# A change to a kernel

A Trainium2 kernel in raw Bass. Each change is traced through the code before it is run; then its result is given, and at the end why.

## The inputs

From the reference program:

~~~python
D_MODEL = 1024
BATCH = 1
SEQ = 128
DEPTH = 1
DEC_BATCH = 1
DEC_SEQ = 1024
PAST_LEN = 128
GRID_W = 64
ML_HEADS = 4
ML_DK = 128
ML_DV = 128
ML_WIDTH = ML_HEADS * ML_DV
HG_HEADS = 4
HG_DK = 128
HG_DV = 128
HG_WIDTH = HG_HEADS * HG_DV
AT_HEADS = 8
AT_KV_HEADS = 2
AT_GROUP = AT_HEADS // AT_KV_HEADS
AT_HD = 64
AT_WIDTH = AT_HEADS * AT_HD
N_BRANCH = 3
BRANCH_W = ML_WIDTH
FFN_HIDDEN = -(-8 * D_MODEL // (3 * 256)) * 256
CHUNK = 64
Q_BLOCK = 128
ROPE_THETA = 10000.0
EPS = 1e-6
IN_SIZES = (ML_HEADS * ML_DK, ML_HEADS * ML_DK, ML_WIDTH, ML_WIDTH, 2 * 2 * ML_HEADS,
            HG_HEADS * HG_DK, 2 * HG_HEADS * HG_DK, HG_WIDTH, HG_WIDTH,
            AT_HEADS * AT_HD, AT_KV_HEADS * AT_HD, AT_KV_HEADS * AT_HD, N_BRANCH * D_MODEL)
IN_COLS = 2 * ML_HEADS * ML_DK + 2 * ML_WIDTH + 4 * ML_HEADS + 3 * HG_HEADS * HG_DK + 2 * HG_WIDTH + (AT_HEADS + 2 * AT_KV_HEADS) * AT_HD + N_BRANCH * D_MODEL
~~~

The reference program's inputs, by name, type and shape:

~~~text
x_prompt: float32 [1, 128, 1024]
x_sample: float32 [1, 1024, 1024]
c: float32 [1, 1024]
cache_k: float32 [1, 1, 128, 2, 64]
cache_v: float32 [1, 1, 128, 2, 64]
state_ml_C: float32 [1, 1, 2, 4, 128, 128]
state_ml_n: float32 [1, 1, 2, 4, 128]
state_ml_m: float32 [1, 1, 2, 4]
state_hg_S: float32 [1, 1, 2, 4, 128, 128]
c_ctx: float32 [1024]
w_ada: float32 [1, 1024, 6144]
b_ada: float32 [1, 6144]
norm1_g: float32 [1, 1024]
norm2_g: float32 [1, 1024]
w_in: float32 [1, 1024, 8464]
ml_gate_b: float32 [1, 2, 2, 4]
ml_norm_g: float32 [1, 512]
hg_lb_logits: float32 [1, 2, 512]
hg_norm_g: float32 [1, 512]
q_norm_g: float32 [1, 64]
k_norm_g: float32 [1, 64]
w_branch: float32 [1, 3, 512, 1024]
w_out: float32 [1, 1024, 1024]
w_ffn_in: float32 [1, 1024, 5632]
w_ffn_out: float32 [1, 2816, 1024]
final_g: float32 [1024]
~~~

## The kernel

This version passes the check below. Parts that the changes do not touch are left out, as marked.

~~~python
from contextlib import ExitStack
import concourse.bass as bass
import numpy as np
from concourse import mybir
F32 = mybir.dt.float32
F32R = mybir.dt.float32r
I32 = mybir.dt.int32
BF16 = mybir.dt.bfloat16
ALU = mybir.AluOpType
ACT = mybir.ActivationFunctionType
AX = mybir.AxisListType
P = 128
D = 1024
KD = D // P
CTX, LAT = 128, 1024
T = CTX + LAT
NT = T // P
TH = T // 3
HT = T // 2
AW = HT + 64
# ... lines 21 to 28 left out
NP = NH // 2
# ... lines 30 to 44 left out
def three_passes(pe, out, lhs, rhs, first, last, onto=False):
    for n, (a, b) in enumerate(HL):
        mm = pe.matmul(out, lhs[a], rhs[b], start=first and n == 0, stop=last and n == 2, skip_group_check=onto)
    return mm
# ... lines 49 to 59 left out
    def sb(self, name, shape, dt=F32):
        return self.stack.enter_context(self.nc.sbuf_tensor(f"{self.tag}_{name}", shape, dt))
# ... lines 62 to 67 left out
class Chain:
    def __init__(self, eng, sem):
        self.eng, self.sem, self.n = eng, sem, 0
        self.i, self.per, self.base = None, 0, 0
    def __call__(self, ins):
        ins.then_inc(self.sem, 1)
        self.n += 1
        self.eng.wait_ge(self.sem, self.value())
# ... lines 76 to 92 left out
def columns(v, link, g, cols, n, done, lo=0, hi=KD):
    b0 = 24 * n
    cols = cols.rearrange("p (t v) -> p t v", v=2)
    shift, scale = slice(lo, hi), slice(KD + lo, KD + hi)
# ... lines 97 to 100 left out
    v.tensor_tensor(g.mod[:, 2 * n + 1, lo:hi, :], cols[:, shift, :], wide(g.vcol[:, b0 + lo:b0 + hi]), ALU.add).then_inc(done, 1)
def front(nc, g):
    io, ps = g.io, g.ps
# ... lines 104 to 108 left out
    with Phase(nc, "prj") as ph:
# ... lines 110 to 122 left out
        junk = stage[:, 1024:2048]
        mg = ph.sb("mg", [P, NT, 2, GR])
        rows = ph.sb("rows", [80, P])
        sig = ph.sb("sig", [P, 16])
        ss, ms, rstd, half = (ph.sb(n, [P, NT]) for n in ("ss", "ms", "rstd", "half"))
# ... lines 128 to 181 left out
        def _(sp):
# ... lines 183 to 196 left out
            for src in (io["b_ada"], io["norm1_g"], io["norm2_g"], io["c_ctx"], io["c"]):
                n = src.shape[0] // P
                sp.dma_start(rows[at:at + n, :], src.rearrange("(r c) -> r c", c=P)).then_inc(rows_in, 16)
# ... lines 200 to 213 left out
            for b in range(1, NB):
# ... lines 215 to 224 left out
                if b == 5:
# ... lines 226 to 236 left out
                    with nc.allow_non_contiguous_dma(reason="a few small columns"):
                        for d in range(2):
                            sp.dma_start(g.decay_dram[:, d, :], dec[32 * d:32 * d + HEADS, :]).then_inc(gout, 16)
                            sp.dma_start(g.outs["ml_m"][:, d:d + 1], ctx_m[32 * d:32 * d + HEADS, :]).then_inc(gout, 16)
# ... lines 241 to 247 left out
        def _(gp):
            gp.memset(g.ident[:], 0.0).then_inc(pool, 1)
            gp.memset(half[:], -0.5).then_inc(pool, 1)
# ... lines 251 to 255 left out
            for n, (t0, nt) in enumerate(GROUPS):
                gp.wait_ge(squared, t0 + nt)
                gp.tensor_scalar(ms[:, t0:t0 + nt], ss[:, t0:t0 + nt], 1.0 / D, EPS, ALU.mult, ALU.add).then_inc(pool, 1)
                gp.wait_ge(pool, 3 + n)
                gp.tensor_tensor(rstd[:, t0:t0 + nt], ms[:, t0:t0 + nt], half[:, t0:t0 + nt], ALU.pow).then_inc(rstd_done, 1)
# ... lines 261 to 266 left out
        def _(pe):
            def turn(n):
# ... lines 269 to 272 left out
                if gi_ == 2:
                    bank = 4 + n % 2
# ... lines 275 to 278 left out
                else:
                    bank = n % 4
# ... lines 281 to 300 left out
            def tile(b, i):
# ... lines 302 to 304 left out
                bank = n % 6
# ... lines 306 to 344 left out
            pe.transpose(VCOL, rows[:], g.ident[0:80, 0:80]).then_inc(vcol_mm, 1)
# ... lines 346 to 418 left out
        def _(act):
            def square(i):
                if i:
                    act.wait_ge(squared, i)
                act.activation(junk, xt[:, i, :], ACT.Square, accum_out=ss[:, i:i + 1]).then_inc(squared, 1)
# ... lines 424 to 427 left out
            def modulate(n, k):
# ... lines 429 to 437 left out
                act.activation(full[:, k, at], x, ACT.Identity,
                               bias=g.mod[:, 1, k, who:who + 1], scale=g.mod[:, 0, k, who:who + 1]).then_inc(h_full, 1)
# ... lines 440 to 447 left out
            def put_tok(b, i):
                n = NT * b + i
                slot = n % 6
                bank = BANK0[i] if b == 0 else (n - NT) % 6
# ... lines 452 to 461 left out
                act.activation(tst[slot][:, 0:width], ps[:, bank, 0:width], FN[b]).then_inc(t_ev, 1)
# ... lines 463 to 497 left out
            for b in range(1, TB):
                if b not in BLOCKS:
                    hi(b + 1)
                for i in range(NT):
# ... lines 502 to 504 left out
                    if b == 1 and i == 7:
                        act.wait_ge(absd, 1)
                        act.activation(cum, cum, ACT.Exp, scale=-1.0).then_inc(lns, 1)
# ... lines 508 to 529 left out
        def _(v):
# ... lines 531 to 538 left out
            def scale(n):
                t0, nt = GROUPS[n]
                v.wait_ge(rstd_done, n + 1)
                for i in range(t0, t0 + nt):
                    v.tensor_scalar(xt[:, i, :], xt[:, i, :], rstd[:, i:i + 1], None, ALU.mult).then_inc(xs_done, 1)
# ... lines 544 to 655 left out
class Fill:
    def __init__(self, nc, hs, g, rows):
        sb = lambda name, shape, dt=F32: hs.enter_context(nc.sbuf_tensor(f"fill_{name}", shape, dt))
# ... lines 659 to 674 left out
        self.hi, self.lo, self.mm, self.ev = (sem(n) for n in ("hi", "lo", "mm", "ev"))
        self.g, self.rows, self.count = g, rows, len(rows)
        self.tiles = self.count + 2
        self.at = {"PE": 0, "ACT": 0, "DVE": 0, "SP": 0}
        self.pending = None
    def _next(self, who, n, most):
        lo = self.at[who]
        self.at[who] = min(lo + n, most)
        return range(lo, self.at[who])
    def bank(self, u):
# ... lines 685 to 701 left out
    def half(self, pe, b):
# ... lines 703 to 727 left out
    def store(self, act, n):
        for u in self._next("ACT", n, 3 * self.count):
# ... lines 730 to 733 left out
            act.activation(self.stage[t], self.g.ps[:, self.bank(u), 0:TH], ACT.Copy).then_inc(self.ev, 1)
# ... lines 735 to 747 left out
def mlstm(nc, g):
    io, ps = g.io, g.ps
    V1 = DK + 1
    SC, TR, CA, CB, YT, CT = range(6)
    OUT = (4, 0, 4)
    with Phase(nc, "mls") as ph:
# ... lines 754 to 764 left out
        cols = ph.sb("cols", [P, NT, 4])
# ... lines 766 to 768 left out
        sq = ph.sb("sq", [P, 3, P])
        ss, ms, rstd, half = (ph.sb(n, [P, NT]) for n in ("ss", "ms", "rstd", "half"))
# ... lines 771 to 773 left out
        sem = {n: ph.sem(n) for n in ("const", "r6", "wsl", "mol", "mask", "misc", "cols", "dx", "wsx", "qw", "smm", "pw",
# ... lines 775 to 780 left out
        def _(sp):
            gate = lambda h, lo, hi: g.gate_dram[h, lo:hi, :].rearrange("r t -> (r t)")
            def early(h):
# ... lines 784 to 788 left out
                for dst, src in ((ub[s][:].rearrange("p d t -> p (d t)"), gate(h, 0, 2).partition_broadcast(P)),
# ... lines 790 to 794 left out
                    sp.dma_start(dst, src).then_inc(loaded[s], 16)
# ... lines 796 to 820 left out
        def _(gp):
            for s in range(2):
                gp.memset(va[s][:, :, DK:V1], 1.0).then_inc(sem["const"], 1)
            gp.memset(half[:], -0.5).then_inc(sem["const"], 1)
# ... lines 825 to 832 left out
            for h in range(HEADS):
# ... lines 834 to 836 left out
                for d in range(2):
                    gp.dma_start(g.outs["ml_s"][d, h * P:h * P + P, :], st[:, d, 0, :]).then_inc(sem["cout"], 16)
                gp.wait_ge(sem["ms"], h + 1)
                gp.tensor_tensor(rstd[:], ms[:], half[:], ALU.pow).then_inc(sem["rstd"], 1)
            gp.wait_ge(sem["cout"], 32 * HEADS)
        @block.tensor
        def _(pe):
# ... lines 844 to 868 left out
            def out(h, n):
# ... lines 870 to 872 left out
                for d in range(2):
                    for j in range(3):
                        t = 3 * n + j
                        c = slice(t * P, t * P + P)
                        to = ps[:, OUT[n] + d, j * V1:j * V1 + V1]
# ... lines 878 to 881 left out
            def work(h):
# ... lines 883 to 904 left out
                pe.wait_ge(sem["cols"], 3 * h + 2)
# ... lines 906 to 924 left out
        def _(act):
            def columns_of(h):
# ... lines 927 to 929 left out
                act.activation(acol[:], c6[:, :, 0:2], ACT.Copy).then_inc(sem["cols"], 1)
                act.activation(cols[:], c6[:, :, 2:6], ACT.Exp).then_inc(sem["cols"], 1)
# ... lines 932 to 934 left out
                act.activation(decb[s][:], decb[s][:], ACT.Exp).then_inc(sem["cols"], 1)
                act.wait_ge(sem["cols"], 3 * h + 1)
# ... lines 937 to 946 left out
            def work(h):
# ... lines 948 to 955 left out
                for n in groups:
# ... lines 957 to 959 left out
                    act.activation(sq[:], y[:, 3 * n:3 * n + 3, :], ACT.Square).then_inc(sem["sq"], 1)
# ... lines 961 to 963 left out
                act.activation(ms[:], ss[:], ACT.Copy, bias=EPS, scale=1.0 / DK).then_inc(sem["ms"], 1)
# ... lines 965 to 972 left out
                act.activation(yt[:].rearrange("p (a n) -> p a n", a=3), ps[:, CA:CA + 3, 0:TH], ACT.Copy,
                               scale=gn[s][:, 0:1]).then_inc(sem["yte"], 1)
# ... lines 975 to 985 left out
        def _(v):
            link = Chain(v, sem["dve"])
            QS = DK ** -0.5
            def work(h):
                s = h % 2
                for n in groups:
# ... lines 992 to 997 left out
                    if n == 0:
                        v.wait_ge(sem["cols"], 3 * h + 3)
# ... lines 1000 to 1037 left out
                for n in groups:
# ... lines 1039 to 1051 left out
                    v.wait_ge(sem["sq"], 3 * h + n + 1)
                    if h and n == 0:
                        v.wait_ge(sem["ms"], h)
                    v.tensor_reduce(ss[:, three], sq[:], AX.X, ALU.add).then_inc(sem["ss"], 1)
                fill.split(v, 2)
                v.wait_ge(sem["rstd"], h + 1)
# ... lines 1058 to 1065 left out
def hgrn(nc, g):
    io, ps = g.io, g.ps
    LEVELS = 8
    OUT = (4, 5, 6)
    with Phase(nc, "hgr") as ph:
# ... lines 1071 to 1082 left out
        sq = tot[1][:, 0, 0:TH].rearrange("p (j c) -> p j c", j=3)
        ss, ms, rstd, half = (ph.sb(n, [P, NT]) for n in ("ss", "ms", "rstd", "half"))
# ... lines 1085 to 1096 left out
        def _(sp):
            def load(h):
# ... lines 1099 to 1102 left out
                for dst, src in ((q[s][:], g.feat_dram[(h + R_HQ) * P:(h + R_HQ) * P + P, :]),
# ... lines 1104 to 1107 left out
                    sp.dma_start(dst, src).then_inc(loaded[s], 16)
# ... lines 1109 to 1129 left out
        def _(gp):
            gp.memset(half[:], -0.5).then_inc(sem["const"], 1)
            gp.memset(ad[:], 0.0).then_inc(sem["const"], 1)
            for h in range(HEADS):
# ... lines 1134 to 1138 left out
                for d in range(2):
                    gp.dma_start(g.outs["hg_s"][d, h * P:h * P + P, :], st[:, d, 0, :]).then_inc(sem["cout"], 16)
                for n in range(3):
                    three = slice(3 * n, 3 * n + 3)
                    gp.wait_ge(sem["ms"], 3 * h + n + 1)
                    gp.tensor_tensor(rstd[:, three], ms[:, three], half[:, three], ALU.pow).then_inc(sem["rstd"], 1)
            gp.wait_ge(sem["cout"], 32 * HEADS)
        @block.tensor
        def _(pe):
            def level(h, l, dirs=(0, 1)):
                s = h % 2
                for d in dirs:
                    bank = 2 * (l % 2) + d
# ... lines 1152 to 1171 left out
            def work(h):
# ... lines 1173 to 1191 left out
                for d in range(2):
# ... lines 1193 to 1198 left out
                    for t in range(NT):
                        bank, col = 2 + 2 * d + t // 5, t % 5 * 64
# ... lines 1201 to 1263 left out
        def _(act):
            def retain(h):
# ... lines 1266 to 1268 left out
                act.activation(kp[:], hf[:], ACT.Sigmoid, scale=-1.0).then_inc(sem["gates"], 1)
                act.activation(tot[0][:], hf[:], ACT.Sigmoid).then_inc(sem["gates"], 1)
            def work(h):
                s = h % 2
                fill.store(act, 5)
                for d in range(2):
                    act.wait_ge(sem["lmm"], 16 * h + 12 + d + 1)
                    kb, qb = far_order(d)
                    for half_ in range(2):
                        at, to = 64 * half_ + 32 * kb, 64 * half_ + 32 * qb
# ... lines 1279 to 1282 left out
                for d in range(2):
                    act.wait_ge(sem["lmm"], 16 * h + 14 + d + 1)
                    kb, qb = far_order(d)
                    rows, to = slice(64 * kb, 64 * kb + 64), slice(64 * qb, 64 * qb + 64)
# ... lines 1287 to 1303 left out
                for n in range(3):
                    act.wait_ge(sem["omm"], 3 * h + n + 1)
                    act.activation(sq.rearrange("p j c -> p (j c)"), ps[:, OUT[n], 0:TH], ACT.Square).then_inc(sem["sq"], 1)
                    act.wait_ge(sem["ss"], 3 * h + n + 1)
                    act.activation(ms[:, 3 * n:3 * n + 3], ss[:, 3 * n:3 * n + 3], ACT.Copy, bias=EPS, scale=1.0 / DK
                                   ).then_inc(sem["ms"], 1)
# ... lines 1310 to 1327 left out
        def _(v):
# ... lines 1329 to 1337 left out
            def work(h):
# ... lines 1339 to 1395 left out
                for n in range(3):
                    three = slice(3 * n, 3 * n + 3)
                    v.wait_ge(sem["sq"], 3 * h + n + 1)
                    if h:
                        v.wait_ge(sem["ms"], 3 * h - 2 + n)
                    v.tensor_reduce(ss[:, three], sq, AX.X, ALU.add).then_inc(sem["ss"], 1)
# ... lines 1402 to 1405 left out
                for n in range(3):
                    three = slice(3 * n, 3 * n + 3)
                    v.wait_ge(sem["rstd"], 3 * h + n + 1)
# ... lines 1409 to 1422 left out
def attention(nc, g):
    io, ps = g.io, g.ps
# ... lines 1425 to 1430 left out
    with Phase(nc, "att") as ph:
# ... lines 1432 to 1468 left out
        use = lambda i, k: 2 + 5 * i + k
        branch_unit = lambda u: (4 * (u // 12) + u % 4, u % 12 // 4)
        @block.sync
        def _(sp):
# ... lines 1473 to 1479 left out
            with nc.allow_non_contiguous_dma(reason="rows of 64 values"):
# ... lines 1481 to 1488 left out
                for kv in range(KV):
                    src = g.tok_dram[:, C_AV + kv * HD:C_AV + kv * HD + HD]
                    sp.dma_start(va[:, 0:8, kv, 0:HD], src[CTX:T, :].rearrange("(t p) v -> p t v", p=P)).then_inc(sem["kv"], 16)
                    sp.dma_start(va[:, 9, kv, 0:HD], src[0:CTX, :]).then_inc(sem["kv"], 16)
# ... lines 1493 to 1496 left out
            sp.dma_start(g.outs["k"], kn[:, 0].rearrange("p h d -> p (h d)")).then_inc(sem["kout"], 16)
            sp.dma_start(g.outs["v"], g.tok_dram[0:CTX, C_AV:C_AV + KV * HD]).then_inc(sem["kout"], 16)
# ... lines 1499 to 1509 left out
        def _(gp):
# ... lines 1511 to 1514 left out
            gp.tensor_tensor(krs[:], kms[:], khalf[:], ALU.pow).then_inc(sem["kpow"], 1)
            gp.wait_ge(sem["qd"], 3)
            gp.tensor_tensor(qrs[:], qms[:], khalf[:, 0:AH], ALU.pow).then_inc(sem["qpow"], 1)
            def rope(n):
                gp.wait_ge(sem["qd"], 4 * n + 4 + 3)
                gp.tensor_tensor(qrs[:], qms[:], khalf[:, 0:AH], ALU.pow).then_inc(sem["qpow"], 1)
# ... lines 1521 to 1543 left out
        def _(pe):
# ... lines 1545 to 1569 left out
            for part in range(2):
                rows = (P, H1)[part]
# ... lines 1572 to 1588 left out
            for c in range(AH):
                kv, at = c // G, slice(c % G * P, c % G * P + P)
# ... lines 1591 to 1620 left out
            def scores(n, kv, j):
                pe.wait_ge(sem["ex"], 9 * n + j + 1)
                out, at = ps[:, ST + j % 3, :], slice(j * P, j * P + P)
# ... lines 1624 to 1640 left out
            def group(i, kv, more):
# ... lines 1642 to 1644 left out
                if more:
                    if kv == 0:
                        pe.wait_ge(sem["part"], 2 * i + 2)
                    else:
                        pe.wait_ge(sem["part"], 2 * i + 3)
# ... lines 1650 to 1667 left out
            pe.wait_ge(sem["part"], 1)
# ... lines 1669 to 1684 left out
        def _(act):
# ... lines 1686 to 1697 left out
            def branch_hi(c):
                act.wait_ge(sem[f"b0y{c}"], 16)
                at = slice(c * TH, c * TH + TH)
# ... lines 1701 to 1711 left out
            for n in range(12):
                act.wait_ge(sem["ktm"], n + 1)
                part, kv, (t0, nt) = n // 6, n // 3 % 2, ((0, 4), (4, 4), (8, 2))[n % 3]
                rows = (P, H1)[part]
                act.activation(kt[part][0:rows, kv, t0 * P:(t0 + nt) * P], ps[0:rows, n % 6, 0:nt * P], ACT.Copy).then_inc(sem["kte"], 1)
# ... lines 1717 to 1722 left out
            for c in range(AH):
                act.activation(prc[:, c * P:c * P + P], ps[:, 4 + c // G, c % G * P:c % G * P + P], ACT.Exp,
                               bias=mxc[:, c:c + 1], scale=QS).then_inc(sem["cex"], 1)
# ... lines 1726 to 1743 left out
            def group(i, kv, more):
# ... lines 1745 to 1747 left out
                for j in range(NT):
                    act.wait_ge(sem["s2"], 9 * n + j + 1)
                    act.wait_ge(sem["pv"], 9 * n + j + 1)
                    act.activation(pt[j % 3][:], ps[:, ST + j % 3, :], ACT.Exp, scale=QS).then_inc(sem["ex"], 1)
# ... lines 1752 to 1783 left out
        def _(v):
# ... lines 1785 to 1790 left out
            def branch_lo(c):
                v.wait_ge(sem["b0yh"], c)
                at = slice(c * TH, c * TH + TH)
# ... lines 1794 to 1804 left out
            for c, (e, t) in enumerate(((0, 0), (1, 1), (0, 1), (1, 0))):
# ... lines 1806 to 1836 left out
            def norm_b(n, table):
                v.wait_ge(sem["qpow"], n + 1)
                if table is not None:
# ... lines 1840 to 1860 left out
            split(0, sem["part"])
            split(1, sem["part"])
# ... lines 1863 to 1867 left out
            heads = lambda bank: ps[:, bank, 0:G * H1].rearrange("p (a n) -> p a n", a=G)
# ... lines 1869 to 1894 left out
            def tile(i, more, more2):
                for kv in range(KV):
                    if more:
# ... lines 1898 to 1902 left out
                        split(kv, sem["part"])
# ... lines 1904 to 1921 left out
def branch_tile(pe, ps, t, ws, y, banks=None, thirds=range(3)):
    ws = [x.rearrange("p (k n) -> p k n", k=4) for x in ws]
    banks = banks or [3 * (t % 2) + c for c in range(3)]
    for c in thirds:
        for k in range(4):
            mm = three_passes(pe, ps[:, banks[c], 0:TH], [x[:, k, t % 4 * P:t % 4 * P + P] for x in ws],
# ... lines 1928 to 1930 left out
QS_ = tuple(slice(64 * lo, 64 * hi) for lo, hi in Q)
def tail(nc, g):
    io, ps = g.io, g.ps
    KB, NB = 4, 3
    KH = KD // 2
    BL = 512
    with Phase(nc, "tail") as ph:
# ... lines 1938 to 1947 left out
        part = [g.xf[:, 4 + i, :] for i in range(2)]
# ... lines 1949 to 1955 left out
        LOW, HIGH = slice(0, KH), slice(KH, KD)
# ... lines 1957 to 1969 left out
        slot = {n: freer[:, 5 * D + D * i:6 * D + D * i] for i, n in enumerate(EARLY)}
        slot_f = {n: free[:, 5 * D + D * i:6 * D + D * i] for i, n in enumerate(EARLY)}
        WT0 = 2 * KH * HT
        slot |= {n: flat_wt[:, WT0 + D * i:WT0 + D * i + D] for i, n in enumerate(LATE_W)}
        weight_hi_lo = {n: [x[:, BL * s:BL * s + BL] for s in range(2)] for n, x in slot.items()}
        sums = [g.zf[:, 8 * T + BL * n:8 * T + BL * n + BL] for n in range(4)]
        block_of = lambda x, n: x[:, BL * n:BL * n + BL]
# ... lines 1977 to 1995 left out
        t2_w = [x_flat[:, BL * p:BL * p + BL] for p in range(NP)]
        o_w = [[freer[:, 5 * D:6 * D], freer[:, 6 * D:7 * D]], [g.zb[:, 9 * D:10 * D], g.zb[:, 10 * D:11 * D]],
               [flat_wt[:, 0:D], flat_wt[:, D:2 * D]]]
        a_w = [[freer[:, 7 * D:7 * D + AW], freer[:, 7 * D + AW:7 * D + 2 * AW]],
               [freer[:, 8 * D + 256:8 * D + 256 + AW], flat_wt[:, WT0 + D:WT0 + D + AW]],
               [flat_wt[:, 2 * D:2 * D + AW], flat_wt[:, 2 * D + AW:2 * D + 2 * AW]]]
        p1 = [flat_wtf[:, 3328 + BL * r:3328 + BL * r + BL] for r in range(2)] + [g.hole[:, BL * r:BL * r + BL] for r in range(2)]
        p7 = [x_flat[:, BL * r:BL * r + BL] for r in range(4)]
        y = [free[:, D * r:D * r + D] for r in range(4)] + [x_flat[:, 2 * D + D * r:3 * D + D * r] for r in range(4)]
        y += [free[:, 4 * D:5 * D]]
        g2, g2p, fg = (x_flat[:, D * n:D * n + D] for n in (6, 7, 8))
        tmp, junk = flat_wtf[:, 7552:7552 + BL], free[:, 5 * D + BL:6 * D]
        CX = 8
        X, Y = (0, 1, 2, 3), (4, 5, 6, 7)
        PRODUCTS = ((0, X, False), (2, X, True), (1, Y, False), (3, X, False), (4, Y, False), (5, X, True), (6, Y, True))
        NU = 7 * NP
        def raw_weight(u):
            n, p = divmod(u, NP)
            if n == 2:
                return t2_w[p]
            return (wrow[p], wrow[NP + p], None, wrow[p][:, BL:D], wrow[p][:, 0:BL], wrow[NP + p][:, 0:BL],
                    wrow[NP + p][:, BL:D])[n]
        def raw_operand(u):
            return a_raw[u % 4] if u else a_first
        def loads_of(u):
            return sum(32 if i < 2 * NP else 16 for i in range(u % 4, u + 1, 4))
        def sums_of(u):
            n, p = divmod(u, NP)
            return {2: NP + 2 * p + 1, 3: NP + 2 * p + 2, 4: p + 1, 5: 3 * NP + p + 1}.get(n, 0)
        ss, ms, rstd = (ph.sb(n, [P, NT]) for n in ("ss", "ms", "rstd"))
        sq = ph.sb("sq", [P, 2 * NT])
        half = ph.sb("half", [P, 1])
        y_in = [ph.sem(f"y_in{k}") for k in range(KB)]
        w_in = [ph.sem(f"w_in{i}") for i in range(2)]
        done_in = [ph.sem(f"done_in{i}") for i in range(2)]
        bg_in = [ph.sem(f"bg_in{i}") for i in range(4)]
        wo_in = [ph.sem(f"wo_in{i}") for i in range(4)]
        x_in = [ph.sem(f"x_in{i}") for i in range(2)]
# ... lines 2034 to 2049 left out
        p1_mm, p1_kept, ctx_mm, last_mm = (ph.sem(n) for n in ("p1_mm", "p1_kept", "ctx_mm", "last_mm"))
        took, scaled_y, added, c_in = (ph.sem(n) for n in ("took", "scaled_y", "added", "c_in"))
        ctx_in, low_in, high_in = (ph.sem(n) for n in ("ctx_in", "low_in", "high_in"))
        y_sq, y_mean, y_rstd, y_done = (ph.sem(n) for n in ("y_sq", "y_mean", "y_rstd", "y_done"))
        y_out = ph.sem("y_out")
        APART = (6, 7, 2)
        GATES = [(n, t) for t in range(4) for n in range(2)] + [(1, t) for t in range(4, 8)]
        GATES += [(2, t) for t in range(4)] + [(n, t) for t in range(4, 8) for n in (0, 2)]
        place = {x: i for i, x in enumerate(GATES)}
        def turn_in(i):
            return {2: 0}.get(i, i - 1)
# ... lines 2061 to 2066 stand in the diff
            def stored(i):
                if i >= 2:
                    sp.wait_ge(taken, place[0, i - 2] + 1)
                sp.dma_start(done[i % 2], g.b0_dram[i * P:i * P + P, :]).then_inc(done_in[i % 2], 16)
# ... lines 2071 to 2141 left out
            def operand(u):
                n, p = divmod(u, NP)
                at, k = PRODUCTS[n][0], k_in[u % 4]
# ... lines 2145 to 2147 left out
                    if p == NP - 1:
                        sp.wait_ge(a_out[n], 32 * NP)
                    r = (NP * (3, 5)[n] + p) * P
                    sp.dma_start(raw_operand(u)[:, 0, :], g.a_dram[r:r + P, 0:64]).then_inc(k, 16)
# ... lines 2152 to 2172 stand in the diff
                sp.wait_ge(a_out[e], 32 * NP - 32)
            weight_row(0)
            operand(0)
            weight_row(1)
# ... lines 2177 to 2188 left out
            for u in range(4, NU):
# ... lines 2190 to 2194 left out
                if u == 7:
                    sp.dma_start(g2p, g.gate_rows[0, D:2 * D].partition_broadcast(P)).then_inc(c_in, 16)
                    sp.dma_start(g2, g.gate_rows[1, D:2 * D].partition_broadcast(P)).then_inc(c_in, 16)
                    sp.dma_start(fg, io["final_g"].partition_broadcast(P)).then_inc(c_in, 16)
                if u == 10:
# ... lines 2200 to 2203 left out
                    residual_in(CX, ctx_in)
# ... lines 2205 to 2207 left out
                    sp.wait_ge(t_done, 4 * NP)
                if u in (37, 38, 39, 40):
                    residual_in(u - 33, high_in)
                if u == 42:
# ... lines 2212 to 2219 stand in the diff
            gp.memset(half[:], -0.5).then_inc(pool, 1)
            for n in range(8 * NB):
                if n >= 4:
                    gp.wait_ge(taken, n - 3)
                r = (8 * GATES[n][0] + GATES[n][1]) * P
                gp.dma_start(bg[n % 4], g.bg_dram[r:r + P, :]).then_inc(bg_in[n % 4], 16)
            for i in range(NT):
                gp.wait_ge(squared, i + 1)
                gp.tensor_scalar(ms[:, i:i + 1], ss[:, i:i + 1], 1.0 / D, EPS, ALU.mult, ALU.add).then_inc(pool, 1)
                gp.wait_ge(pool, i + 2)
                gp.tensor_tensor(rstd[:, i:i + 1], ms[:, i:i + 1], half[:], ALU.pow).then_inc(rstd_done, 1)
# ... lines 2231 to 2252 left out
            def inverse(i, early, late, n):
                gp.wait_ge(y_sq, late)
                gp.wait_ge(y_mean, early)
                gp.tensor_tensor(ms[:, i:i + 1], ms[:, i:i + 1], sq[:, n:n + 1], ALU.add).then_inc(pool, 1)
                gp.wait_ge(pool, NT + 1 + (1 if i == CX else i - 2 if i >= 4 else i + 6))
                gp.tensor_tensor(rstd[:, i:i + 1], ms[:, i:i + 1], half[:], ALU.pow).then_inc(y_rstd, 1)
            for p in range(NP):
                gp.wait_ge(k_lo, 2 * p + 1)
                low, up = wrow[p][:, 0:BL], wrow[p][:, BL:D]
                gp.tensor_tensor(low, up, low, ALU.subtract).then_inc(t_done, 1)
            for p in range(NP):
# ... lines 2264 to 2267 left out
                low, up, other = wrow[p][:, 0:BL], wrow[p][:, BL:D], wrow[r][:, BL:D]
                gp.tensor_tensor(t2_w[p], other, low, ALU.subtract).then_inc(t_done, 1)
                gp.tensor_tensor(up, other, up, ALU.subtract).then_inc(t_done, 1)
            inverse(CX, 1, 2, 2 * CX + 1)
            for p in range(NP):
                low = wrow[NP + p][:, 0:BL]
                gp.wait_ge(k_lo, 2 * (NP + p) + 1)
                gp.wait_ge(t_done, NP + 2 * p + 1)
                gp.tensor_tensor(low, low, t2_w[p], ALU.subtract).then_inc(t_done, 1)
            for r in range(4):
                inverse(4 + r, 6 + r, 11 + r, 2 * (4 + r))
            for r in range(4):
                inverse(r, 2 + r, 15 + r, 2 * r + 1)
        @block.scalar
        def _(act):
            def branch_hi(n, k):
                act.wait_ge(y_in[k], 16)
                act.activation(ys[n][:, k, :], ys[n][:, KB + k, :].bitcast(F32), ACT.Copy).then_inc(y_hi, 1)
            def weight_hi(n, s):
                act.wait_ge(w_in[s], 16)
# ... lines 2288 to 2322 left out
            def square(i):
# ... lines 2324 to 2326 left out
                act.activation(xs[i % 2], x1[i % 2], ACT.Square, accum_out=ss[:, i:i + 1]).then_inc(squared, 1)
            def normed(i):
                act.wait_ge(rstd_done, i + 1)
                act.activation(xs[i % 2], x1[i % 2], ACT.Copy, scale=rstd[:, i:i + 1]).then_inc(xs_done, 1)
# ... lines 2331 to 2358 left out
            for i in range(2, NT - 1):
# ... lines 2360 to 2364 left out
                if i == 3:
                    act.wait_ge(f_in[0], 16)
                    ffn_hi(0, block_of(raw[0], A11))
                    for n, at in ((1, 2), (3, 3), (4, 1)):
                        act.wait_ge(f_sum, at)
                        ffn_hi(n, slot_f[n][:, BL:2 * BL])
# ... lines 2371 to 2420 left out
            def operand_hi(u):
                n, p = divmod(u, NP)
                e, wide_w, lo = u % 3, D if n < 2 else BL, 0 if n < 2 else 2
# ... lines 2424 to 2429 left out
                act.activation(o_w[e][0][:, 0:wide_w], raw_weight(u), ACT.Copy).then_inc(k_hi, 1)
                act.wait_ge(k_in[u % 4], loads_of(u))
                act.activation(in_units(a_w[e][0])[:, lo:, :], raw_operand(u)[:, lo:, :], ACT.Copy).then_inc(k_hi, 1)
# ... lines 2433 to 2435 left out
            def square_y(i, h, at, n, early=0):
                act.wait_ge(added, at)
                if n > 1:
                    act.wait_ge(y_sq, n - 1)
                act.activation(junk, y[i][:, BL * h:BL * h + BL], ACT.Square, scale=1.0 / 32.0,
                               accum_out=sq[:, 2 * i + h:2 * i + h + 1]).then_inc(y_sq, 1)
                if early:
                    act.wait_ge(y_sq, n)
                    act.activation(ms[:, i:i + 1], sq[:, 2 * i + h:2 * i + h + 1], ACT.Copy, bias=EPS).then_inc(y_mean, 1)
# ... lines 2445 to 2455 left out
            for u in range(2, NU):
# ... lines 2457 to 2462 left out
                if u == 26:
                    square_y(CX, 0, 1, 1, 1)
                if u == 27:
                    square_y(CX, 1, 2, 2)
                if 28 <= u < 32:
                    square_y(u - 28, 0, u - 28 + 3, u - 28 + 3, 1)
                if u in (60, 62, 64, 66):
                    r = (u - 60) // 2
                    square_y(4 + r, 1, 15 + r, 7 + r, 1)
                if 70 <= u < 74:
# ... lines 2473 to 2478 stand in the diff
            def branch_lo(n, k):
                x = ys[n]
                v.wait_ge(y_hi, k + 1)
                v.tensor_tensor(x[:, KB + k, :], x[:, KB + k, :].bitcast(F32), x[:, k, :].bitcast(F32), ALU.subtract).then_inc(y_lo, 1)
# ... lines 2483 to 2493 left out
            for n in (1, 2):
                for t in range(8):
# ... lines 2496 to 2510 left out
                    to, by = (x.rearrange("p (a n) -> p a n", a=3) for x in (into if n == 1 and t >= 4 else part[t % 2], bg[m % 4]))
                    if n == 1 and t == 2:
                        v.tensor_tensor(to[:, 0:2], ps[:, APART[0]:APART[0] + 2, 0:TH], by[:, 0:2], ALU.mult)
                        v.tensor_tensor(to[:, 2], ps[:, APART[2], 0:TH], by[:, 2], ALU.mult).then_inc(taken, 1)
                    else:
                        v.tensor_tensor(to, ps[:, 3 * (t % 2):3 * (t % 2) + 3, 0:TH], by, ALU.mult).then_inc(taken, 1)
# ... lines 2517 to 2519 left out
                    if n == 1 and t < 4:
                        link(v.tensor_tensor(into, into, part[t % 2], ALU.add))
                    if n == 2:
                        v.tensor_tensor(into, into, part[t % 2], ALU.add).then_inc(summed, 1)
# ... lines 2524 to 2551 left out
            def modulated(i):
# ... lines 2553 to 2559 left out
                v.tensor_tensor(x, ps[:, 4 + 2 * (i % 2):6 + 2 * (i % 2), :].rearrange("p a (k n) -> p (a k) n", n=P),
                                by(2, slice(0, KD)), ALU.mult).then_inc(scaled, 1)
# ... lines 2562 to 2623 left out
            def weights_first():
                r = raw[0]
                v.wait_ge(f_in[0], 16)
                v.tensor_tensor(slot_f[4][:, BL:2 * BL], block_of(r, A21), block_of(r, A22), ALU.add).then_inc(f_sum, 1)
                v.wait_ge(f_sum, 1)
                v.tensor_tensor(slot_f[1][:, BL:2 * BL], slot_f[4][:, BL:2 * BL], block_of(r, A11), ALU.subtract).then_inc(f_sum, 1)
                v.tensor_tensor(slot_f[3][:, BL:2 * BL], block_of(r, A11), block_of(r, A21), ALU.subtract).then_inc(f_sum, 1)
                v.wait_ge(f_sum, 3)
                ffn_lo(0, block_of(r, A11), 1)
                for n, at in ((1, 2), (3, 3), (4, 4)):
                    ffn_lo(n, slot_f[n][:, BL:2 * BL], at)
# ... lines 2635 to 2691 left out
            def operand_lo(u):
                n = u // NP
                e, wide_w, lo = u % 3, D if n < 2 else BL, 0 if n < 2 else 2
                v.wait_ge(k_hi, 2 * u + 1)
                v.tensor_tensor(o_w[e][1][:, 0:wide_w], raw_weight(u), o_w[e][0][:, 0:wide_w].bitcast(F32), ALU.subtract).then_inc(k_lo, 1)
# ... lines 2697 to 2699 left out
                v.tensor_tensor(in_units(a_w[e][1])[:, lo:, :], raw_operand(u)[:, lo:, :], in_units(a_w[e][0])[:, lo:, :].bitcast(F32),
                                ALU.subtract).then_inc(k_lo, 1)
            def gate_in(i, h, src, by, at, n, bank=True):
                v.tensor_tensor(tmp, src, by[:, BL * h:BL * h + BL], ALU.mult).then_inc(took if bank else scaled_y, 1)
                v.wait_ge(took if bank else scaled_y, at)
                part = y[i][:, BL * h:BL * h + BL]
                v.tensor_tensor(part, part, tmp, ALU.add).then_inc(added, 1)
                v.wait_ge(added, n)
            def norm(i, at):
                v.wait_ge(y_rstd, at)
                v.scalar_tensor_tensor(out=y[i], in0=y[i], scalar=rstd[:, i:i + 1], in1=fg,
                                       op0=ALU.mult, op1=ALU.mult).then_inc(y_done, 1)
# ... lines 2712 to 2749 left out
            for u in range(2, NU):
                operand_lo(u)
                if u == 23:
# ... lines 2753 to 2755 left out
                    for c in range(2):
                        gate_in(CX, c, ps[:, 6 + c, :], g2p, c + 1, c + 1)
                if 24 <= u < 28:
# ... lines 2759 to 2761 left out
                    gate_in(r, 0, ps[:, X[r], :], g2, 3 + r, 3 + r)
                if u == 32:
                    norm(CX, 1)
                if u in (35, 36):
                    v.wait_ge(k_mm, 3 * NP)
                    v.wait_ge(p1_kept, 4)
                    for r in (2 * u - 70, 2 * u - 69):
                        v.tensor_tensor(p1[r], p1[r], ps[:, Y[r], :], ALU.add).then_inc(took, 1)
                if 37 <= u < 41:
                    r = u - 37
                    v.wait_ge(took, 10)
                    gate_in(r, 1, p1[r], g2, r + 1, 7 + r, False)
                if u in (46, 47):
                    v.wait_ge(k_mm, 4 * NP)
                    v.wait_ge(t_done, 4 * NP)
                    for r in (2 * u - 92, 2 * u - 91):
                        v.tensor_tensor(p7[r], p1[r], ps[:, X[r], :], ALU.add).then_inc(took, 1)
                if 48 <= u < 52:
                    r = u - 48
                    v.wait_ge(high_in, 128)
                    gate_in(4 + r, 0, p1[r], g2, 5 + r, 11 + r, False)
                if u in (57, 59, 61, 63):
                    r = (u - 57) // 2
                    v.wait_ge(k_mm, 5 * NP)
                    v.wait_ge(took, 14)
                    v.tensor_tensor(p7[r], p7[r], ps[:, Y[r], :], ALU.add).then_inc(took, 1)
                    v.wait_ge(took, 15 + r)
                    gate_in(4 + r, 1, p7[r], g2, 9 + r, 15 + r, False)
                if 68 <= u < 72:
                    r = u - 68
                    v.wait_ge(k_mm, 6 * NP)
                    gate_in(4 + r, 0, ps[:, X[r], :], g2, 19 + r, 19 + r)
                if u >= 73:
                    norm(u - 69, u - 71)
            def last(r):
                v.wait_ge(last_mm, r + 1)
                gate_in(r, 1, ps[:, Y[r], :], g2, 23 + r, 23 + r)
            last(0)
# ... lines 2800 to 2807 stand in the diff
        def _(pe):
            for m in range(16):
                n, t, s = 1 + m // 8, m % 8, m % 8 // 4
                if n == 2 and t == 0:
# ... lines 2812 to 2833 left out
            def out(i, k):
                for n in range(2):
                    ins = three_passes(pe, ps[:, 2 * (i % 2) + n, :], [x[:, k, i * P:i * P + P] for x in h],
# ... lines 2837 to 2857 left out
            def product(n, q):
# ... lines 2859 to 2861 left out
                for k in range(KH):
                    ins = three_passes(pe, ps[:, BANK[n][q], 0:width(q)], [x[:, k, :] for x in ws],
# ... lines 2864 to 2889 left out
                        else:
                            pe.wait_ge(FREED[n], 2 * j + q - 1)
                        product(n, q)
            with pe.Fori(0, 10) as i:
                for s in range(2):
                    step(2 * i + 1 + s)
            step(L)
            def rows(u, r, start=False, stop=False, onto=False, bank=None, cols=0):
                e, lo = u % 3, 128 + 128 * r
                return three_passes(pe, ps[:, PRODUCTS[u // NP][1][r] if bank is None else bank, :],
                                    [x[:, lo:lo + P] for x in a_w[e]], [x[:, cols:cols + BL] for x in o_w[e]],
                                    start, stop, onto)
            def context(u):
                for c in range(2):
                    ins = rows(u, -1, u == 0, u == 2 * NP - 1, False, 6 + c, BL * c)
                return ins
            FREE_X = {1: (p1_kept, 1), 2: None, 3: (took, 3), 4: (took, 7), 5: (took, 11), 6: (took, 15)}
            def unit(u):
                n, p = divmod(u, NP)
                onto = PRODUCTS[n][2]
# ... lines 2910 to 2917 left out
                for r in range(4):
# ... lines 2919 to 2921 left out
                    if u == 2 * NP and r >= 2:
                        pe.wait_ge(took, r - 1)
                    ins = rows(u, r, p == 0 and not onto, p == NP - 1, onto)
# ... lines 2925 to 2927 left out
                    if u == 0:
                        pe.wait_ge(x_done, 2 * NH)
                        pe.wait_ge(c_done, 2 * NH - 1)
                    ins = context(u)
                ins.then_inc(k_mm, 1)
            for u in range(NU - 3):
                unit(u)
            for r in range(4):
                for u in range(NU - 3, NU):
                    if r == 0:
                        pe.wait_ge(k_lo, 2 * u + 2)
                    ins = rows(u, r, False, u == NU - 1, True)
                ins.then_inc(last_mm, 1)
OUTS = [("y_prompt", [CTX, D]), ("y_sample", [LAT, D]), ("k", [CTX, KV * HD]), ("v", [CTX, KV * HD]),
        ("ml_s", [2, HEADS * P, DK + 1]), ("ml_m", [HEADS, 2]), ("hg_s", [2, HEADS * P, DK])]
def build(nc, io, outs):
    with ExitStack() as stack:
        g = Core()
        g.io, g.outs = io, outs
# ... lines 2947 to 2957 left out
        sb = lambda n, s, d=F32: stack.enter_context(nc.sbuf_tensor(n, s, d))
        g.ps = stack.enter_context(nc.psum_tensor("ps", [P, 8, 512], F32))
# ... lines 2960 to 3000 left out
def lay_out(i):
    w_in = np.asarray(i["w_in"])[0]
    o = {}
    at = {}
# ... lines 3005 to 3007 left out
        at[name] = w_in[:, pos:pos + n]
# ... lines 3009 to 3012 left out
    last = np.concatenate([at["ak"], at["av"], at["mg"]], axis=1)
    feat = np.concatenate([at["mq"], at["mk"], at["hq"], at["hf"]], axis=1)
    o["w_tok"] = np.ascontiguousarray(wt)
    o["w_tok_last"] = units(last, TLAST)[0]
# ... lines 3017 to 3064 left out
def kernel(**inputs):
# ... lines 3066 to 3071 left out
    outs = {name: nc.dram_tensor(f"out_{name}", shape, F32, kind="ExternalOutput").ap() for name, shape in OUTS}
    build(nc, io, outs)
    r = run_bass_kernel_spmd(nc, [arrays], core_ids=[0]).results[0]
    y_prompt, y_sample, k, v, ml_s, ml_m, hg_s = (np.asarray(r[f"out_{name}"]) for name, _ in OUTS)
    kv = (1, 1, CTX, KV, HD)
    ml_s = ml_s.reshape(1, 1, 2, HEADS, DK, DK + 1)
    return (y_prompt[None], y_sample[None], k.reshape(kv), v.reshape(kv), np.ascontiguousarray(ml_s[..., :DK]),
            np.ascontiguousarray(ml_s[..., DK]), np.ascontiguousarray(ml_m.T)[None, None],
            hg_s.reshape(1, 1, 2, HEADS, DK, DK))
~~~

## The check

Each version is built for the chip and then run in the instruction-level simulator with its race detector on. The run must end, and the outputs must be finite and agree with the reference within bounds. A version can fail by a data race, a semaphore race, a deadlock, NaN or inf, wrong values, a read of memory that it has not written, or a refusal by the build. The simulator fills memory that was never written with NaN and refuses most reads of bytes that still belong to an earlier tile.

## Change 1, to the kernel above

~~~diff
--- before.py
+++ after.py
@@ -2061,6 +2061,16 @@
         def first_index(n, q):
             return 7 * q + n + 1
         FIRST_LO = {0: 1, 1: 2, 2: 5, 3: 3, 4: 4, 5: 6, 6: 7}
+        def rows_of(i):
+            if i == CX:
+                return 0, 64
+            v = 1 + 2 * (i % 4)
+            return v * P + 64 * (i // 4), (v + 1) * P + 64 * (i // 4)
+        def put_rows(eng, i, at, n):
+            r, to = rows_of(i)[n], 64 * (1 - n if i == CX else n)
+            eng.wait_ge(y_done, at)
+            dst = g.outs["y_prompt"][r:r + 64, :] if i == CX else g.outs["y_sample"][r - CTX:r - CTX + 64, :]
+            eng.dma_start(dst, y[i][to:to + 64, :]).then_inc(y_out, 16)
         block = ph.block()
         @block.sync
         def _(sp):
@@ -2152,21 +2162,13 @@
                 lo = 1 if n < 2 else 2
                 r = (NP * at + p) * P
                 sp.dma_start(raw_operand(u)[:, lo:, :], in_units(g.a_dram[r:r + P, 64 * lo - 64:HT])).then_inc(k, 16)
-            def rows_of(i):
-                if i == CX:
-                    return 0, 64
-                v = 1 + 2 * (i % 4)
-                return v * P + 64 * (i // 4), (v + 1) * P + 64 * (i // 4)
             def residual_in(i, sem):
                 for n, r in enumerate(rows_of(i)):
                     at = 64 * (1 - n if i == CX else n)
                     sp.dma_start(y[i][at:at + 64, :], g.x1_dram[r:r + 64, :]).then_inc(sem, 16)
             def put_y(i, at):
-                sp.wait_ge(y_done, at)
-                for n, r in enumerate(rows_of(i)):
-                    to = 64 * (1 - n if i == CX else n)
-                    dst = g.outs["y_prompt"][r:r + 64, :] if i == CX else g.outs["y_sample"][r - CTX:r - CTX + 64, :]
-                    sp.dma_start(dst, y[i][to:to + 64, :]).then_inc(y_out, 16)
+                for n in range(2):
+                    put_rows(sp, i, at, n)
             sp.wait_ge(f_lo, 7 * L + 6)
             sp.wait_ge(mm, 14 * L + 2)
             for e in range(2):
@@ -2212,8 +2214,10 @@
                     put_y(CX, 1)
             for i in (4, 5, 6, 7):
                 put_y(i, i - 2)
-            for i in range(4):
+            for i in range(2):
                 put_y(i, i + 6)
+            for i in (2, 3):
+                put_rows(sp, i, i + 6, 0)
             sp.wait_ge(y_out, 32 * NT)
         @block.gpsimd
         def _(gp):
@@ -2473,6 +2477,9 @@
                     square_y(u - 66, 0, u - 70 + 19, u - 70 + 11)
             for r in range(4):
                 square_y(r, 1, 23 + r, 15 + r)
+            for r in (2, 3):
+                put_rows(act, r, r + 6, 1)
+            act.wait_ge(y_out, 32 * NT)
         @block.vector
         def _(v):
             link = Chain(v, dve)
@@ -2800,8 +2807,8 @@
             last(1)
             norm(0, 6)
             last(2)
+            last(3)
             norm(1, 7)
-            last(3)
             norm(2, 8)
             norm(3, 9)
         @block.tensor
~~~

### Trace

1. The hunks, in order.
- Hunk 1: `rows_of` moves up to the level of `tail`. A new `put_rows(eng, i, at, n)` waits on `y_done` and issues one 64-row DMA from `y[i]` to `y_prompt` or `y_sample`, +16 on `y_out`.
- Hunk 2: the local `rows_of` goes; `put_y` becomes two calls of `put_rows(sp, ...)`.
- Hunk 3: SP stores tiles 0 and 1 whole, and only half `n = 0` of tiles 2 and 3.
- Hunk 4: ScalarE stores half `n = 1` of tiles 2 and 3, then waits `y_out >= 32 * NT`.
- Hunk 5: on VectorE `last(3)` moves ahead of `norm(1, 7)`. It touches bank `Y[3] = 7`, `tmp`, `y[1]`, `y[3]`, `took`, `added`, `y_rstd`, `y_done`.

2. Do the moved names resolve? `rows_of` reads `CX` and `P`. `CX = 8` is set in `tail` above the new place, and the `v` inside it is a local. `put_rows` reads `y_done`, `y_out`, `y` and `g`, all set before `block = ph.block()`. `residual_in` now finds `rows_of` one scope further out, with the same body.

3. Are the addresses those of the old `put_y`? T = 1152, NT = 9, CTX = 128.
- i = 8: rows (0, 64); n = 0 writes `y_prompt[0:64]` from `y[8][64:128]`, n = 1 writes `[64:128]` from `[0:64]`.
- i = 0: v = 1, rows (128, 256), so `y_sample[0:64]` and `[128:192]`.
- i = 2: v = 5, rows (640, 768). SP writes `y_sample[512:576]` from partitions 0 to 63. ScalarE writes `[640:704]` from partitions 64 to 127.
- i = 3: v = 7, rows (896, 1024). SP writes `[768:832]`, ScalarE `[896:960]`.
- i = 7: rows (960, 1088), so `[832:896]` and `[960:1024]`, the last rows of LAT = 1024.

Each 64-row block has one writer, and none has lost its writer.

4. Is a DMA from ScalarE legal for these operands? The Trainium skill, in "DMA: Bandwidth & Descriptors", states that a DMA issued from ACT is HWDGE like one from SP, and that cast and accumulate need GpSimd. `y[2]` and `y[3]` are `free[:, D * r:D * r + D]`; SP moves the other partition half of the same views to the same F32 output. The partition range comes from dim 0, and each row is a contiguous run of 1024 elements. Nothing here asks for a cast, an accumulate or a transpose.

5. The count on `y_out`. SP issues 2 DMAs for tile 8, 8 for tiles 4 to 7, 4 for tiles 0 and 1, and 2 for tiles 2 and 3: 16 DMAs. ScalarE issues 2. The total is 18 × 16 = 288 = `32 * NT`. Can 288 be reached by different increments? The same page warns that a partial count on a semaphore shared by DMAs in flight can pass before one has landed. Both printed waits ask for 288, which needs all 18 complete, from either queue. The lines that might wait on `y_out` at a lower value are left out. A wait there at 32, for tile 8, would be affected only if not ordered before ScalarE's stores, which sit behind `y_done >= 8`.

6. The count on `y_done`, one per `norm`. `norm(CX, 1)` gives 1. For u ≥ 73 `norm(u - 69, u - 71)` runs tiles 4 to 7 with `at` 2 to 5, so u ends at 76, NU = 77 and NP = 11. After these `y_done` is 5. Then tiles 0, 1, 2, 3 give 6, 7, 8, 9, and hunk 5 keeps that order. All increments come from VectorE, attached to the instruction itself. The Trainium skill, in "PSUM — Partial Sum Buffer", states that such an update fires on completion and that the VectorE queue is strict FIFO. ScalarE waits at r + 6 = 8 for `y[2]` and at 9 for `y[3]`, exactly the increments of `norm(2, 8)` and `norm(3, 9)`, the last writers of those tiles.

7. The counts on `took` and `added` after the move. `took`: 1 and 2 at u = 23, 3 to 6 at u = 24 to 27, 7 to 10 at u = 35 and 36, 11 to 14 at u = 46 and 47, 15 to 18 at u = 57 to 63, 19 to 22 at u = 68 to 71. `last(r)` gives 23 + r, on `added` too. `norm` increments neither, and `last(0)` to `last(3)` stay in order, so `last(3)` still waits on 26 and 26.

8. Does the new VectorE order form a cycle? The order is `last(0)`, `last(1)`, `norm(0, 6)`, `last(2)`, `last(3)`, `norm(1, 7)`, `norm(2, 8)`, `norm(3, 9)`.
- `last(3)` needs `last_mm >= 4`. TensorE's closing loop waits only on `k_lo >= 2 * u + 2` for u = 74 to 76, up to 154, raised by `operand_lo(76)` before `last(0)`. It does not depend on the `y_done` increments of tiles 0 to 3.
- `norm(1, 7)` needs `y_rstd >= 7`. GpSimd's order is tile 8, tiles 4 to 7, then r = 0 gives 6 and r = 1 gives 7. `inverse(1, 3, 16, 3)` needs `y_sq >= 16`, from `square_y(1, 1, 24, 16)`, which needs `added >= 24` from `last(1)`.
- `norm(3, 9)` needs `y_sq >= 18`, from `square_y(3, 1, 26, 18)`, which needs `last(3)`, issued earlier.

Every wait points back to work that VectorE has already issued.

9. Does ScalarE block work it still owes? The new waits on `y_done` come after `square_y(3, 1, 26, 18)`, its last compute instruction, so `y_sq` reaches 18 before it stops at `y_done >= 8`. Its wait at 288 follows its own two DMAs. SP's wait at 288 needs those two, and they need only `y_done`. Both engines are released once `norm(3, 9)` and the stores finish.

10. Does the move leave a data access unordered?
- `tmp`: `last(2)` ends with `v.wait_ge(added, 25)`, so its add has read `tmp` before `last(3)` overwrites it.
- Bank 7: the read follows `last_mm >= 4`, raised on the last matmul of r = 3. TensorE writes nothing afterwards.
- `y[1]`: `norm(1, 7)` overwrites what `square_y(1, 1, 24, 16)` reads. The chain `y_sq` 16, `inverse`, `y_rstd` 7 orders them.
- `y[3][:, 512:1024]`: written by `last(3)`, read by ScalarE behind `act.wait_ge(added, 26)`.
- `norm(1, 7)` follows `v.wait_ge(added, 26)` and touches `y[1]`, `rstd[:, 1:2]` and `fg`, which `last(3)` does not write.
- The two stores of one tile are both reads of SBUF, on disjoint partitions, into disjoint DRAM rows.

11. The removed block held one wait, `sp.wait_ge(y_done, at)`. It now stands in `put_rows` ahead of each DMA, so SP repeats the same value twice per tile; the second is already met. No SBUF, PSUM or semaphore is added.

12. Weighing. No certain fault was found: addresses match, the 18 stores sum to 288, and the reorder has no cycle. The riskiest new access is ScalarE's DMA read of `y[3][64:128, :]` against the write by `norm(3, 9)`, closed by `eng.wait_ge(y_done, at)` with `at = 9`. The remaining risk is `y_out` being raised from two queues, where both printed waits take the full total. The version is expected to pass.

Verdict before the run: it passes the check (chance of passing: 82 in 100).

### Result

The version passed the check.

## Why change 1 passed

A near version failed with a data race:

~~~text
PsumBankConflict: PSUM bank conflict (core 0): DVE READ(ps) and the earlier PE WRITE(ps) both use PSUM bank 7, partitions 0-31, and nothing orders them: the earlier instruction is PE instruction #14700 and engine DVE is only synchronized with PE instructions through #14691.
Prior Instruction I-19260 :  PE Matmult out=[dt.float32@ps_set+3840:[[4096, 128], [1, 256]]] in=[dt.float32r@zb_set+9472:[[11392, 128], [1, 256]], dt.float32r@wt_set+6144:[[8192, 128], [1, 128]]] start_tensor_calc=False stop_tensor_calc=True tile_size=(128, 128) tile_position=(0, 0)  update:S[tail_last_mm]++1
[cut]
~~~

From that version to this one (the hunks that bear on the fault; 6 others are left out):

~~~diff
--- before.py
+++ after.py
@@ -2816,16 +2804,9 @@
                 v.wait_ge(last_mm, r + 1)
                 gate_in(r, 1, ps[:, Y[r], :], g2, 23 + r, 23 + r)
-            def last_part(c):
-                part = y[3][:, BL:D][:, ENDS[c]]
-                v.wait_ge(last_mm, 4 + c)
-                v.tensor_tensor(tmp[:, ENDS[c]], ps[:, Y[3], ENDS[c]], g2[:, BL:D][:, ENDS[c]], ALU.mult).then_inc(took, 1)
-                v.wait_ge(took, 26 + c)
-                v.tensor_tensor(part, part, tmp[:, ENDS[c]], ALU.add).then_inc(added, 1)
             last(0)
             last(1)
             norm(0, 6)
             last(2)
-            last_part(0)
-            last_part(1)
+            last(3)
             norm(1, 7)
             norm(2, 8)
@@ -2959,13 +2940,9 @@
             for u in range(NU - 3):
                 unit(u)
-            for r in range(3):
+            for r in range(4):
                 for u in range(NU - 3, NU):
                     if r == 0:
                         pe.wait_ge(k_lo, 2 * u + 2)
                     ins = rows(u, r, False, u == NU - 1, True)
-                ins.then_inc(last_mm, 1)
-            for part in ENDS:
-                for u in range(NU - 3, NU):
-                    ins = rows(u, 3, False, u == NU - 1, True, part=part)
                 ins.then_inc(last_mm, 1)
 OUTS = [("y_prompt", [CTX, D]), ("y_sample", [LAT, D]), ("k", [CTX, KV * HD]), ("v", [CTX, KV * HD]),
~~~

The most exposed place is VectorE's read of bank `Y[3] = 7` in `last(3)`, which the change moves earlier. The deciding rule is in the Trainium skill, "PSUM — Partial Sum Buffer": two engines must be kept apart by bank × quadrant, even on disjoint columns. The message applies the same rule. Here `v.wait_ge(last_mm, r + 1)` waits for 4, and `ins.then_inc(last_mm, 1)` raises 4 on the last matmul of r = 3, the final write to that bank. That page states that matmuls complete in program order.

The near version split r = 3 by `for part in ENDS:`, raising `last_mm` to 4 after columns 0 to 255 and to 5 after columns 256 to 511. `last_part(0)` waited `4 + c` = 4, so its read was unordered with the second half's writes.

The message fits: offset 3840 = 7 × 512 + 256 is the second half of bank 7, and #14700 − #14691 = 9 equals 3 units × 3 passes. I-19260 carries the `last_mm` update, so it is that half's last matmul. The reader is unnamed, likely the multiply in `last_part(0)`. That page measures collisions on disjoint columns on trn2; neither version's chip behaviour was run.

The trace in hindsight. The bank 7 line of step 10 decided it: the read follows `last_mm >= 4` and TensorE writes nothing afterwards. Steps 5 to 8 recount: 18 × 16 = 288, `y_done` 8 and 9, `took` and `added` 26, `k_lo` 154. Step 11 is false in one detail: SP waits twice per tile only for tiles 8, 4 to 7, 0 and 1, and once each for tiles 2 and 3, which changes nothing. 

Step 5 rested on left-out lines for lower waits on `y_out`; the pass settles that doubt, and `y_out` raised from two queues, for the simulator only. Step 4 took the dtype of `free` from SP's stores, its definition being left out. Step 12 ranked ScalarE's DMA read riskiest; that access holds, while the near version broke at bank 7.

To carry over. When a VectorE read of PSUM is moved earlier or split by columns, check that the semaphore value it waits for covers every matmul into that whole bank × quadrant that does not itself wait for the read, not only those into the columns being read.
